# A change to a kernel

A Trainium2 kernel in Tile for eight cores. Each change is traced through the code before it is run; then its result is given, and at the end why.

## The inputs

From the reference program:

~~~python
D_MODEL = 2048
BATCH = 1
SEQ = 512
DEPTH = 1
CHUNK = 64
N_MIXERS = 2
N_RWKV = (DEPTH + N_MIXERS - 1) // N_MIXERS
N_MAMBA = DEPTH // N_MIXERS
RWKV_HEAD = 64
RWKV_HEADS = D_MODEL // RWKV_HEAD
LORA_DECAY = 96
LORA_ICLR = 96
LORA_VALUE = 64
LORA_GATE = 256
GN_EPS = 64e-5
SSM_INNER = 2 * D_MODEL
SSM_HEAD = 64
SSM_HEADS = SSM_INNER // SSM_HEAD
SSM_GROUPS = 8
SSM_HPG = SSM_HEADS // SSM_GROUPS
SSM_STATE = 128
SSM_CONV = 4
SSM_BC = SSM_GROUPS * SSM_STATE
SSM_CONV_DIM = SSM_INNER + 2 * SSM_BC
SSM_PROJ = SSM_INNER + SSM_CONV_DIM + SSM_HEADS
FFN_HIDDEN = 5504
FFN_CONV = 3
RMS_EPS = 1e-6
N_MOD = 6
kernel_name = "rwkv7_mamba2_convffn_sandwich_adaln_trunk"
~~~

## The kernel

This version passes the check below. Parts that the changes do not touch are left out, as marked.

~~~python
from contextlib import ExitStack
import ml_dtypes
import numpy as np
import concourse.bass as bass
from concourse import mybir
F = mybir.dt.float32
BF = mybir.dt.bfloat16
A = mybir.AluOpType
ACT = mybir.ActivationFunctionType
GROUPS = [list(range(8))]
ALL = ("core_a", "core_b", "hbm")
D = 2048
T = 512
EXPM05 = 0.6065306597126334
PSUM = bass.MemoryType.PSUM
def input_shard_spec():
    c2 = (None, ALL)
    return {
        "norm_mix_pre": c2,
        "norm_mix_post": c2,
        "norm_ffn_pre": c2,
        "norm_ffn_post": c2,
# ... lines 23 to 39 left out
def _consts():
    bf = ml_dtypes.bfloat16
    p = np.arange(128)
    ident = np.eye(128, dtype=np.float32)
# ... lines 44 to 46 left out
    bd32 = same.astype(np.float32)
# ... lines 48 to 52 left out
    low = (i[:, None] > j[None, :]).astype(np.float32)
    up = (i[:, None] < j[None, :]).astype(np.float32)
    id32 = (i[:, None] == j[None, :]).astype(np.float32)
    seg = np.ones((128, 512), np.float32)
    seg[:, 0::32] = 0.0
    cf = np.concatenate([low, up, id32, bd32, seg, np.ones((128, 128), np.float32)], 1).astype(np.float32)
    sel = np.zeros((8, 8, 64), np.float32)
    for r in range(8):
        sel[r, r] = 1.0
    return cb, cf, sel.reshape(8, 512)
def kernel(tc, ins, outs):
    nc = tc.nc
    V, S, G, PE = nc.vector, nc.scalar, nc.gpsimd, nc.tensor
    out = outs[0]
    rid = nc.sync.partition_id()
# ... lines 68 to 70 left out
    sel_d = nc.inline_tensor(sel_np, name="cst_s")
    root = ExitStack()
    def pool(name, bufs=1, space=None, stack=root, side="left"):
        if space is None:
            return stack.enter_context(tc.tile_pool(name=name, bufs=bufs, side=side))
        return stack.enter_context(tc.tile_pool(name=name, bufs=bufs, space=space))
    with root:
        cp = pool("cst")
        cb = cp.tile([128, cb_np.shape[1]], BF, name="cb")
        cf = cp.tile([128, cf_np.shape[1]], F, name="cf")
        ident = cb[:, 0:128]
# ... lines 82 to 85 left out
        low, up, id32 = cf[:, 0:32], cf[:, 32:64], cf[:, 64:96]
        bd32 = cf[:, 96:224]
        seg = cf[:, 224:736]
        onesf = cf[:, 736:864]
        wp = pool("wts")
        w_o = wp.tile([128, 2, D], BF, name="w_o")
        w_out = wp.tile([128, 6, D], BF, name="w_out")
        mhalf = cp.tile([128, 1], F, name="mhalf")
        G.memset(mhalf[:], -0.5)
        crow = cp.tile([16, 128], BF, name="crow")
        nc.sync.dma_start(out=crow[:], in_=ins["c"].rearrange("o (k p) -> (o k) p", p=128))
        ph = ExitStack()
        px = ExitStack()
# ... lines 99 to 101 left out
        xp = pool("px", stack=px, side="right")
        sm = xp
        adab = sm.tile([1, 6, 256], BF, name="adab")
        adat = sm.tile([1, 6, 256], BF, name="adat")
        nrow = sm.tile([1, 4, 256], BF, name="nrow")
        sel = cp.tile([8, 8, 64], F, name="sel")
        nc.scalar.dma_start(out=sel[:], in_=sel_d[:].rearrange("p (r c) -> p r c", r=8))
        ada1 = xp.tile([128, 16, 2, 256], BF, name="ada1")
        ada_v = ins["ada_w"].rearrange("(k p) (j r c) -> r p k j c", p=128, j=6, r=8)
        for q in range(4):
            for j in range(2):
# ... lines 113 to 121 left out
        for i, n in enumerate(["norm_mix_pre", "norm_mix_post", "norm_ffn_pre", "norm_ffn_post"]):
            nc.scalar.dma_start(out=nrow[:, i, :], in_=ins[n][:, :])
        xs = []
        for tb in range(4):
            xt = xp.tile([128, D], BF, name=f"x{tb}")
            nc.sync.dma_start(out=xt[:], in_=ins["x"][0, tb * 128 : (tb + 1) * 128, :])
            xs.append(xt)
        nc.scalar.dma_start(out=cf[:], in_=cf_d[:])
        vrow = cp.tile([128, 128], BF, name="vrow")
        G.memset(vrow[:], 0.0)
# ... lines 132 to 135 left out
        frow = cp.tile([48, 128], BF, name="frow")
# ... lines 137 to 145 left out
        lw = hp_.tile([128, 16, 96], BF, name="lw")
        lwm = hp_.tile([128, 16, 96], BF, name="lwm")
# ... lines 148 to 151 left out
        w_rkv = hp_.tile([128, 16, 3, 256], BF, name="w_rkv")
# ... lines 153 to 156 left out
        w2 = hp_.tile([96, 256], BF, name="w2")
        a2 = hp_.tile([96, 256], BF, name="a2")
        g2 = hp_.tile([128, 2, 256], BF, name="g2")
# ... lines 160 to 167 left out
        ps_t = pool("ps_t", bufs=2, space=PSUM, stack=pa)
        sc = ExitStack()
        th = sm.tile([16, 128], F, name="th")
        S.activation(th[:], crow[:], ACT.Tanh, scale=0.5)
        V.scalar_tensor_tensor(th[:], th[:], 1.0, crow[:], op0=A.add, op1=A.mult)
        csl = sm.tile([16, 128], BF, name="csl")
        V.tensor_scalar(csl[:], th[:], 0.5, None, op0=A.mult)
        pst = ps_a.tile([128, 256], BF, name="pst")
        PE.transpose(pst[:, 0:16], csl[:], ident[0:16, 0:16])
        cT = cp.tile([128, 16], BF, name="cT")
        V.tensor_copy(cT[:], pst[:, 0:16])
        pst2 = ps_a.tile([128, 256], BF, name="pst2")
        PE.transpose(pst2[:, 0:128], vrow[:], ident)
        vT = cp.tile([128, 128], F, name="vT")
        V.tensor_copy(vT[:], pst2[:, 0:128])
        PE.transpose(pst2[:, 128:176], frow[:], ident[0:48, 0:48])
        fT = cp.tile([128, 48], F, name="fT")
# ... lines 185 to 187 left out
        hw0 = cp.tile([128, 2], F, name="hw0")
        V.tensor_scalar(hw0[:], w0T, 0.5, None, op0=A.mult)
        ha0 = cp.tile([128, 2], F, name="ha0")
        V.tensor_scalar(ha0[:], a0T, 0.5, None, op0=A.mult)
        omka = cp.tile([128, 2], F, name="omka")
        V.tensor_scalar(omka[:], kaT, -1.0, 1.0, op0=A.mult, op1=A.add)
        g1ps = ps_a.tile([1, 512], F, name="g1ps")
        for k in range(16):
            PE.matmul(g1ps[:], lhsT=cT[:, k : k + 1], rhs=ada1[:, k, :, :].rearrange("p j c -> p (j c)"), start=(k == 0), stop=(k == 15))
        badd = sm.tile([1, 6, 256], F, name="badd")
        V.tensor_tensor(badd[:], adab[:], adat[:], op=A.add)
        mrow = sm.tile([1, 2, 256], F, name="mrow")
        V.tensor_tensor(mrow[:], g1ps[:].rearrange("p (j c) -> p j c", j=2), badd[:, 0:2, :], op=A.add)
        srow = sm.tile([1, 2, 256], F, name="srow")
        V.scalar_tensor_tensor(srow[:, 0, :], mrow[:, 1, :], 1.0, nrow[:, 0, :], op0=A.add, op1=A.mult)
        V.tensor_copy(srow[:, 1, :], mrow[:, 0, :])
        grow = sm.tile([8, 512], F, name="grow")
        with tc.collective(replica_groups=GROUPS, shared_outs=[grow[:]], sems=1) as cc:
            inc = cc.remote_dma_broadcast_einops(
                grow[:], srow[:].rearrange("p j c -> p (j c)"), remote_sem=cc.sems[0], repeat="R p f -> S (R p) f")
            cc.wait_inc(cc.sems[0], inc, acquire=[grow[:]])
        hT = hp_.tile([128, 16, 520], BF, name="hT")
        xx = hp_.tile([128, 16, T], BF, name="xx")
        G.memset(hT[:, :, 0:8], 0.0)
        st = sm.tile([128, 8], F, name="st")
        junk = xp.tile([128, D], BF, name="junk")
        xns = []
        for tb in range(4):
            S.activation(junk[:], xs[tb][:], ACT.Square, accum_out=st[:, tb : tb + 1])
            V.tensor_scalar(st[:, 4 + tb : 5 + tb], st[:, tb : tb + 1], 1.0 / D, 1e-6, op0=A.mult, op1=A.add)
            G.tensor_tensor(st[:, 4 + tb : 5 + tb], st[:, 4 + tb : 5 + tb], mhalf[:], op=A.pow)
            V.tensor_scalar(xs[tb][:], xs[tb][:], st[:, 4 + tb : 5 + tb], None, op0=A.mult)
        for k in range(16):
            pt = ps_t.tile([128, T], BF, name="pt")
# ... lines 222 to 227 left out
        gps = ps_a.tile([128, 2, 2, 8], F, name="gps")
# ... lines 229 to 232 left out
        g1T = cp.tile([128, 2, 16], F, name="g1T")
# ... lines 234 to 239 left out
        a2p = pool("ada2", bufs=3, stack=px, side="right")
        g2ps = ps_a.tile([1, 1024], F, name="g2ps")
        for q in range(8):
            at = a2p.tile([128, 2, 4, 256], BF, name="at")
# ... lines 244 to 254 left out
        mrow2 = sm.tile([1, 4, 256], F, name="mrow2")
        V.tensor_tensor(mrow2[:], g2ps[:].rearrange("p (j c) -> p j c", j=4), badd[:, 2:6, :], op=A.add)
        srow2 = sm.tile([1, 4, 256], F, name="srow2")
# ... lines 258 to 261 left out
        grow2 = cp.tile([8, 1024], F, name="grow2")
        with tc.collective(replica_groups=GROUPS, shared_outs=[grow2[:]], sems=1) as cc:
            inc = cc.remote_dma_broadcast_einops(
                grow2[:], srow2[:].rearrange("p j c -> p (j c)"), remote_sem=cc.sems[0], repeat="R p f -> S (R p) f")
            cc.wait_inc(cc.sems[0], inc, acquire=[grow2[:]])
        pa.close()
        pb = ExitStack()
        ps_l = pool("ps_l", bufs=2, space=PSUM, stack=pb)
        ps_r = pool("ps_r", space=PSUM, stack=pb)
        plo = ps_l.tile([96, T], F, name="pl")
# ... lines 272 to 274 left out
        lsd = hp_.tile([96, T], BF, name="lsd")
# ... lines 276 to 279 left out
        lgw = hp_.tile([96, T], BF, name="lgw")
        lga = hp_.tile([96, T], BF, name="lga")
        lgg = hp_.tile([128, 2, T], BF, name="lgg")
        with tc.collective(replica_groups=GROUPS, shared_outs=[lgw[:], lga[:], lgg[:]], sems=1) as cc:
# ... lines 284 to 286 left out
            inc += cc.remote_dma_broadcast_einops(lgg[:], lsd[64:96, :], remote_sem=s0, repeat="R (h i) t -> S (R i) h t", sizes={"h": 2})
            cc.wait_inc(s0, inc, acquire=[lgw[:], lga[:], lgg[:]])
        ld = pp.tile([128, 2, T], F, name="ld")
        aT = pp.tile([128, 2, T], BF, name="aT")
        gT = pp.tile([128, 2, T], BF, name="gT")
        rT = pp.tile([128, 2, T], BF, name="rT")
        kT = pp.tile([128, 2, T], BF, name="kT")
        vvT = pp.tile([128, 2, T], BF, name="vvT")
        mp = pool("mix", bufs=3, stack=ph)
        prk = [[ps_r.tile([128, T], F, name=f"prk{j}{c}") for c in range(2)] for j in range(3)]
        for k in range(16):
            for j in range(3):
                t1 = mp.tile([128, T], BF, name="t1")
# ... lines 300 to 303 left out
        for c in range(2):
            cs_ = slice(c * 128, (c + 1) * 128)
            pz = ps_l.tile([128, T], F, name="pl")
            PE.matmul(pz[:], lhsT=w2[:, cs_], rhs=lgw[:], start=True, stop=True)
            S.activation(ld[:, c, :], pz[:], ACT.Tanh, scale=0.5, bias=hw0[:, c : c + 1])
            pz = ps_l.tile([128, T], F, name="pl")
            PE.matmul(pz[:], lhsT=a2[:, cs_], rhs=lga[:], start=True, stop=True)
            S.activation(aT[:, c, :], pz[:], ACT.Tanh, scale=0.5, bias=ha0[:, c : c + 1])
            pz = ps_l.tile([128, T], F, name="pl")
# ... lines 313 to 325 left out
        sp = pool("scan", stack=scs)
# ... lines 327 to 331 left out
        def big(name, dt=BF):
            p_ = sp if name in ("rh", "rk", "yb", "yc2", "rs_", "ybf") else sp1
            return p_.tile([128, 2, T], dt, name=name)
# ... lines 335 to 343 left out
        pcs = sp1.tile([128, 2, 16], F, name="pcs")
# ... lines 345 to 349 left out
        rn = big("rn", F)
        for c in range(2):
            pss = ps1.tile([128, T], F, name="p1")
            PE.matmul(pss[:], lhsT=ones_bd, rhs=sq[:, c, :], start=True, stop=True)
            S.activation(rn[:, c, :], pss[:], ACT.Sqrt)
        V.tensor_scalar(rn[:], rn[:], 1e-12, None, op0=A.max)
        V.reciprocal(rn[:], rn[:])
# ... lines 357 to 369 left out
        pcb = sp1.tile([128, 2, 16], BF, name="pcb")
# ... lines 371 to 378 left out
        arz = sp1.tile([128, 2, 2, 4, 2, 128], BF, name="arz")
        qz = sp.tile([128, 2, 2, T], BF, name="qz")
        mbd = sp.tile([128, 16, 2, 128], BF, name="mbd")
# ... lines 382 to 390 left out
        dp = sp.tile([128, 16, 2, 64], BF, name="dp")
# ... lines 392 to 396 left out
        x0 = sp.tile([128, 4, 2, 2, 128], BF, name="x0", tag="x0")
        for nm, srct in (("v", vvT), ("b", bp), ("k", kp), ("a", ah)):
            pt = ps1.tile([128, 4, 2, 128], BF, name="p1")
# ... lines 400 to 404 left out
            else:
                tk = sp.tile([128, 4, 2, 128], BF, name="tk_" + nm)
                S.activation(tk[:], pt[:], ACT.Copy)
                tok[nm] = tk
        lkr = sp.tile([128, 4, 2, 2, 384], BF, name="lkr")
        for tb in range(4):
            ts_ = slice(tb * 128, (tb + 1) * 128)
            for c in range(2):
                for par in range(2):
                    pk = ps1.tile([128, 384], F, name="p1")
# ... lines 415 to 417 left out
        lev = sp.tile([128, 4, 4, 96], F, name="lev0")
        pl0 = ps2.tile([128, 4, 4, 32], F, name="pl0")
        pl1 = ps2.tile([128, 4, 4, 32], F, name="pl1")
        for tb in range(4):
# ... lines 422 to 431 left out
        b16 = [128, 4, 4, 32]
        def bc16(m):
            return m.unsqueeze(1).unsqueeze(1).broadcast_to(b16)
        V.tensor_tensor(lev[:, :, :, 0:32], pl0[:], bc16(low), op=A.mult)
# ... lines 436 to 440 left out
        w_in = wip.tile([128, 16, 1392], BF, name="w_in")
# ... lines 442 to 451 left out
        tbd = sp.tile([128, 4, 4, 128], BF, name="tbd")
        for step in range(5):
            nx = sp.tile([128, 4, 4, 96], F, name="lev1" if step % 2 == 0 else "lev0")
            lv = psl.tile([128, 4, 512], F, name="lv")
            for r in range(4):
                rs = slice(32 * r, 32 * r + 32)
                lvr = lv[:, r, 0:384].rearrange("p (h x) -> p h x", h=4)
                for q in range(4):
                    qs = slice(32 * q, 32 * q + 32)
                    for h in range(4):
# ... lines 462 to 466 left out
                        PE.matmul(lvr[qs, h, 64:96], lhsT=id32[rs, :], rhs=u[:, 64:96], start=False, stop=True)
# ... lines 468 to 481 left out
        wu = sp.tile([128, 4, 2, 2, 128], BF, name="wu")
        for tb in range(4):
            pv = ps3.tile([128, 2, 2, 64], F, name="p3")
# ... lines 485 to 488 left out
        for tb in range(4):
            pw = ps3.tile([128, 2, 2, 128], F, name="p3")
# ... lines 491 to 494 left out
        for c in range(2):
            pq = ps3.tile([128, T], F, name="p3")
# ... lines 497 to 507 left out
        pM = psm.tile([128, 4, 512], F, name="pM")
        pN = psm.tile([128, 4, 512], F, name="pN")
        nt = sp.tile([128, 4, 4, 2, 64], F, name="nt")
# ... lines 511 to 534 left out
        yps = [psy.tile([128, T], F, name=f"y{c}") for c in range(2)]
        sal = sp.tile([128, 16, 2, 64], BF, name="sal")
        for ci in range(16):
            tb, cc_ = ci // 4, ci % 4
            if ci < 15:
                if ci == 0:
                    V.tensor_copy(sal[:, 1], nt[:, 0, 0])
                else:
                    pS = pss_.tile([128, 2, 64], F, name="pS")
# ... lines 544 to 556 left out
        yb, yc2 = big("yb"), big("yc2")
        rs_ = sp.tile([128, 2, T], F, name="rs_", tag="x0")
        ybf = big("ybf", F)
        for c in range(2):
            S.activation(yb[:, c, :], yps[c][:], ACT.Copy)
            pm = pss_.tile([128, T], F, name="pm")
# ... lines 563 to 565 left out
            pm = pss_.tile([128, T], F, name="pm")
            PE.matmul(pm[:], lhsT=mean_bd, rhs=yc2[:, c, :], start=True, stop=True)
            V.tensor_scalar(rs_[:, c, :], pm[:], 64e-5, None, op0=A.add)
            S.activation(rs_[:, c, :], rs_[:, c, :], ACT.Sqrt)
            V.reciprocal(rs_[:, c, :], rs_[:, c, :])
            V.tensor_tensor(ybf[:, c, :], ybf[:, c, :], rs_[:, c, :], op=A.mult)
            V.tensor_scalar(yb[:, c, :], ybf[:, c, :], lnw[:, c : c + 1], lnb[:, c : c + 1], op0=A.mult, op1=A.add)
            pm = pss_.tile([128, T], F, name="pm")
# ... lines 574 to 578 left out
        def reduce_scatter(dst, src):
            with tc.collective(replica_groups=GROUPS, shared_outs=[dst[:]], shared_ins=[src[:]], sems=1) as cc:
                inc = cc.remote_dma_broadcast_einops(
                    dst[:], src[:], remote_sem=cc.sems[0],
                    reduce="R (S p) b c -> S (p b) c", op=A.add)
                cc.wait_inc(cc.sems[0], inc, acquire=[dst[:]], acquire_for_writing=[src[:]])
        ptp = pool("part", side="right")
        part = ptp.tile([128, 4, D], BF, name="part")
        yr = ptp.tile([64, D], BF, name="yr")
        pho = ExitStack()
        pso = pool("pso", bufs=4, space=PSUM, stack=pho)
        for tb in range(4):
            ts_ = slice(tb * 128, (tb + 1) * 128)
            for n in range(4):
                po = pso.tile([128, 512], F, name="po")
                for c in range(2):
                    PE.matmul(po[:], lhsT=yb[:, c, ts_], rhs=w_o[:, c, n * 512 : (n + 1) * 512], start=(c == 0), stop=(c == 1))
                if n % 2:
                    S.activation(part[:, tb, n * 512 : (n + 1) * 512], po[:], ACT.Copy)
                else:
                    V.tensor_copy(part[:, tb, n * 512 : (n + 1) * 512], po[:])
        reduce_scatter(yr, part)
        scs.close()
        pps.close()
        ep = pool("ep")
        xr = ep.tile([64, D], BF, name="xr")
        xrv = ins["x"].rearrange("o (b r p) d -> r o b p d", b=4, r=8)
        for b in range(4):
            nc.sync.dma_start(out=xr[b::4, :], in_=xrv[bass.ds(rid, 1), 0, b, :, :].squeeze(0))
        gmb = ep.tile([64, 2, D], BF, name="gmb")
        g2T = ep.tile([128, 2, 16], F, name="g2T")
        for i, j in ((0, 0), (1, 3)):
            for n in range(4):
                po = pso.tile([128, 512], F, name="po")
                for h in range(2):
                    PE.matmul(po[0:64, h * 256 : h * 256 + 256], lhsT=sel[:, 2 * n + h, :], rhs=grow2[:, j * 256 : j * 256 + 256], start=True, stop=True)
                S.activation(gmb[:, i, n * 512 : (n + 1) * 512], po[0:64, :], ACT.Copy)
        po = pso.tile([128, 512], F, name="po")
        for i, j in ((0, 2), (1, 1)):
            for h in range(2):
                o = j * 256 + h * 128
                PE.transpose(po[:, i * 16 + h * 8 : i * 16 + h * 8 + 8], grow2[:, o : o + 128], id32[0:8, 0:8])
        V.tensor_copy(g2T[:].rearrange("p a (r h) -> p a h r", h=2), po[:, 0:32].rearrange("p (a h r) -> p a h r", a=2, h=2))
        pho.close()
        def rms_scale(dst, src, junk_t, cols):
            S.activation(junk_t[:], src[:], ACT.Square, accum_out=cols[:, 0:1])
            V.tensor_scalar(cols[:, 1:2], cols[:, 0:1], 1.0 / D, 1e-6, op0=A.mult, op1=A.add)
            G.tensor_tensor(cols[:, 1:2], cols[:, 1:2], mhalf[0:64, :], op=A.pow)
            V.tensor_scalar(dst[:], src[:], cols[:, 1:2], None, op0=A.mult)
        st2 = ep.tile([64, 8], F, name="st2")
        junk2 = ep.tile([64, D], BF, name="xo")
        t64 = ep.tile([64, D], F, name="t64", tag="t64")
        x1 = ep.tile([64, D], F, name="x1")
        xn2 = ep.tile([64, D], BF, name="xn2")
        rms_scale(t64, yr, junk2, st2[:, 0:2])
        V.tensor_tensor(t64[:], t64[:], gmb[:, 0, :], op=A.mult)
        V.tensor_tensor(x1[:], t64[:], xr[:], op=A.add)
        rms_scale(xn2, x1, junk2, st2[:, 2:4])
        pz_ = ExitStack()
        psz = pool("psz", space=PSUM, stack=pz_)
        ph2 = psz.tile([128, 16, 64], BF, name="ph2")
        for k in range(16):
            PE.transpose(ph2[:, k, :], xn2[:, k * 128 : (k + 1) * 128], ident[0:64, 0:64])
        h2s = ep.tile([128, 16, 64], BF, name="h2s")
        h2f = ep.tile([128, 16, 64], F, name="t64b", tag="t64")
        V.tensor_tensor(h2f[:], ph2[:], g2T[:, 0, :].unsqueeze(2).broadcast_to([128, 16, 64]), op=A.mult)
        V.tensor_tensor(
            h2s[:].rearrange("p k (b q) -> p k b q", b=4), h2f[:].rearrange("p k (q b) -> p k b q", b=4),
            g2T[:, 1, :].unsqueeze(2).unsqueeze(2).broadcast_to([128, 16, 4, 16]), op=A.add)
        h2a = ep.tile([128, 8, 16, 64], BF, name="h2a")
        with tc.collective(replica_groups=GROUPS, shared_outs=[h2a[:]], sems=1) as cc:
            inc = cc.remote_dma_broadcast_einops(
                h2a[:].rearrange("p r k t -> p r (k t)"), h2s[:].rearrange("p k t -> p (k t)"), remote_sem=cc.sems[0], repeat="R p f -> S p R f")
            cc.wait_inc(cc.sems[0], inc, acquire=[h2a[:]])
        pz_.close()
        ffs = ExitStack()
        fp = pool("ffn", bufs=2, stack=ffs)
        pfi = ExitStack()
        psu = pool("psu", bufs=3, space=PSUM, stack=pfi)
        psv = pool("psv", bufs=4, space=PSUM, stack=pfi)
        hid = ep.tile([128, 6, T], BF, name="hid")
        def h2rhs(k):
            return h2a[:, :, k, :].rearrange("p r (b q) -> p b r q", b=4)
        def conv(ps, n, s, j):
            u = fp.tile([128, 528], BF, name=f"u{s}")
            G.memset(u[0:n, 0:16], 0.0)
            S.activation(u[0:n, 16:528], ps, ACT.Copy)
            o = fp.tile([128, T], F, name=f"cv{s}")
            w = [fT[0:n, (s * 4 + t) * 6 + j : (s * 4 + t) * 6 + j + 1] for t in range(4)]
            V.tensor_scalar(o[0:n, :], u[0:n, 16:528], w[2], w[3], op0=A.mult, op1=A.add)
            V.scalar_tensor_tensor(o[0:n, :], u[0:n, 15:527], w[1], o[0:n, :], op0=A.mult, op1=A.add)
            V.scalar_tensor_tensor(o[0:n, :], u[0:n, 14:526], w[0], o[0:n, :], op0=A.mult, op1=A.add)
            return o
        for j in range(6):
# ... lines 673 to 678 left out
            for o, m in cols:
                pu = psu.tile([128, T], F, name="pu")
# ... lines 681 to 687 left out
            tg = fp.tile([128, T], F, name="tg")
# ... lines 689 to 691 left out
        for tb in range(4):
            ts_ = slice(tb * 128, (tb + 1) * 128)
            for nq in range(4):
                pv = psv.tile([128, 512], F, name="pv")
                for j in range(6):
                    n = 128 if j < 5 else 48
                    PE.matmul(pv[:], lhsT=hid[0:n, j, ts_], rhs=w_out[0:n, j, nq * 512 : (nq + 1) * 512], start=(j == 0), stop=(j == 5))
                if nq % 2:
                    S.activation(part[:, tb, nq * 512 : (nq + 1) * 512], pv[:], ACT.Copy)
                else:
                    V.tensor_copy(part[:, tb, nq * 512 : (nq + 1) * 512], pv[:])
        fr = ep.tile([64, D], BF, name="fr")
        reduce_scatter(fr, part)
        t64 = ep.tile([64, D], F, name="t64c", tag="t64")
        junk2 = ep.tile([64, D], BF, name="xo")
        rms_scale(t64, fr, junk2, st2[:, 4:6])
        V.tensor_tensor(t64[:], t64[:], gmb[:, 1, :], op=A.mult)
        xo = ep.tile([64, D], BF, name="xo")
        V.tensor_tensor(xo[:], t64[:], x1[:], op=A.add)
        pfi.close()
        ffs.close()
        finp = pool("finp")
        fin = finp.tile([64, 8, D], BF, name="fin")
        with tc.collective(replica_groups=GROUPS, shared_outs=[fin[:]], sems=1) as cc:
            inc = cc.remote_dma_broadcast_einops(fin[:], xo[:], remote_sem=cc.sems[0], repeat="R p f -> S p R f")
            cc.wait_inc(cc.sems[0], inc, acquire=[fin[:]])
        ov = out.rearrange("o (b r p) d -> o b p r d", b=4, r=8)
        for b in range(4):
            nc.sync.dma_start(out=ov[0, b], in_=fin[b::4, :, :])
~~~

## The check

Each version is built for the chip and then run in the instruction-level simulator with its race detector on. The run must end, and the outputs must be finite and agree with the reference within bounds. A version can fail by a data race, a semaphore race, a deadlock, NaN or inf, wrong values, a read of memory that it has not written, or a refusal by the build. The simulator fills memory that was never written with NaN and refuses most reads of bytes that still belong to an earlier tile. Tile gives a tile its slot at its first write; tiles of one tag take their slots in the order in which the code first writes them, while other ready work may be reordered; a deadlock over slots is found when the kernel is built.

## Change 1, to the kernel above

~~~diff
--- before.py
+++ after.py
@@ -55,10 +55,11 @@
     id32 = (i[:, None] == j[None, :]).astype(np.float32)
     seg = np.ones((128, 512), np.float32)
     seg[:, 0::32] = 0.0
-    cf = np.concatenate([low, up, id32, bd32, seg, np.ones((128, 128), np.float32)], 1).astype(np.float32)
-    sel = np.zeros((8, 8, 64), np.float32)
-    for r in range(8):
-        sel[r, r] = 1.0
+    cf = np.concatenate([low, up, id32, bd32, seg, (p[:, None] // 2 == p[None, :] // 2) / float(D)], 1).astype(np.float32)
+    sel = np.zeros((8, 4, 128), np.float32)
+    for n in range(4):
+        for q in range(128):
+            sel[4 * (q % 2) + n, n, q] = 1.0
     return cb, cf, sel.reshape(8, 512)
 def kernel(tc, ins, outs):
     nc = tc.nc
@@ -86,12 +87,15 @@
         low, up, id32 = cf[:, 0:32], cf[:, 32:64], cf[:, 64:96]
         bd32 = cf[:, 96:224]
         seg = cf[:, 224:736]
-        onesf = cf[:, 736:864]
+        pairm = cf[:, 736:864]
         wp = pool("wts")
         w_o = wp.tile([128, 2, D], BF, name="w_o")
         w_out = wp.tile([128, 6, D], BF, name="w_out")
         mhalf = cp.tile([128, 1], F, name="mhalf")
         G.memset(mhalf[:], -0.5)
+        b20 = cp.tile([128, 2], F, name="b20")
+        G.memset(b20[:, 0:1], 6.931471805599453)
+        G.memset(b20[:, 1:2], 64e-5)
         crow = cp.tile([16, 128], BF, name="crow")
         nc.sync.dma_start(out=crow[:], in_=ins["c"].rearrange("o (k p) -> (o k) p", p=128))
         ph = ExitStack()
@@ -104,9 +108,21 @@
         adab = sm.tile([1, 6, 256], BF, name="adab")
         adat = sm.tile([1, 6, 256], BF, name="adat")
         nrow = sm.tile([1, 4, 256], BF, name="nrow")
-        sel = cp.tile([8, 8, 64], F, name="sel")
-        nc.scalar.dma_start(out=sel[:], in_=sel_d[:].rearrange("p (r c) -> p r c", r=8))
-        ada1 = xp.tile([128, 16, 2, 256], BF, name="ada1")
+        sel = cp.tile([8, 4, 128], F, name="sel")
+        nc.scalar.dma_start(out=sel[:], in_=sel_d[:].rearrange("p (r c) -> p r c", r=4))
+        xs = [xp.tile([128, D], BF, name=f"x{tb}") for tb in range(4)]
+        th = sm.tile([16, 128], F, name="th")
+        csl = sm.tile([16, 128], BF, name="csl")
+        badd = sm.tile([1, 6, 256], F, name="badd")
+        mrow = sm.tile([1, 2, 256], F, name="mrow")
+        srow = sm.tile([1, 2, 256], F, name="srow")
+        grow = sm.tile([8, 512], F, name="grow")
+        st = sm.tile([128, 8], F, name="st")
+        mrow2 = sm.tile([1, 4, 256], F, name="mrow2")
+        srow2 = sm.tile([1, 4, 256], F, name="srow2")
+        pada = ExitStack()
+        adap = pool("adap", stack=pada, side="right")
+        ada1 = adap.tile([128, 16, 2, 256], BF, name="ada1")
         ada_v = ins["ada_w"].rearrange("(k p) (j r c) -> r p k j c", p=128, j=6, r=8)
         for q in range(4):
             for j in range(2):
@@ -121,11 +137,8 @@
         nc.sync.dma_start(out=adat[:], in_=tt_[bass.ds(rid, 1), :, :, :].squeeze(0))
         for i, n in enumerate(["norm_mix_pre", "norm_mix_post", "norm_ffn_pre", "norm_ffn_post"]):
             nc.scalar.dma_start(out=nrow[:, i, :], in_=ins[n][:, :])
-        xs = []
         for tb in range(4):
-            xt = xp.tile([128, D], BF, name=f"x{tb}")
-            nc.sync.dma_start(out=xt[:], in_=ins["x"][0, tb * 128 : (tb + 1) * 128, :])
-            xs.append(xt)
+            nc.sync.dma_start(out=xs[tb][:], in_=ins["x"][0, tb * 128 : (tb + 1) * 128, :])
         nc.scalar.dma_start(out=cf[:], in_=cf_d[:])
         vrow = cp.tile([128, 128], BF, name="vrow")
         G.memset(vrow[:], 0.0)
@@ -167,10 +180,8 @@
         ps_a = pool("ps_a", space=PSUM, stack=pa)
         ps_t = pool("ps_t", bufs=2, space=PSUM, stack=pa)
         sc = ExitStack()
-        th = sm.tile([16, 128], F, name="th")
         S.activation(th[:], crow[:], ACT.Tanh, scale=0.5)
         V.scalar_tensor_tensor(th[:], th[:], 1.0, crow[:], op0=A.add, op1=A.mult)
-        csl = sm.tile([16, 128], BF, name="csl")
         V.tensor_scalar(csl[:], th[:], 0.5, None, op0=A.mult)
         pst = ps_a.tile([128, 256], BF, name="pst")
         PE.transpose(pst[:, 0:16], csl[:], ident[0:16, 0:16])
@@ -194,14 +205,10 @@
         g1ps = ps_a.tile([1, 512], F, name="g1ps")
         for k in range(16):
             PE.matmul(g1ps[:], lhsT=cT[:, k : k + 1], rhs=ada1[:, k, :, :].rearrange("p j c -> p (j c)"), start=(k == 0), stop=(k == 15))
-        badd = sm.tile([1, 6, 256], F, name="badd")
         V.tensor_tensor(badd[:], adab[:], adat[:], op=A.add)
-        mrow = sm.tile([1, 2, 256], F, name="mrow")
         V.tensor_tensor(mrow[:], g1ps[:].rearrange("p (j c) -> p j c", j=2), badd[:, 0:2, :], op=A.add)
-        srow = sm.tile([1, 2, 256], F, name="srow")
         V.scalar_tensor_tensor(srow[:, 0, :], mrow[:, 1, :], 1.0, nrow[:, 0, :], op0=A.add, op1=A.mult)
         V.tensor_copy(srow[:, 1, :], mrow[:, 0, :])
-        grow = sm.tile([8, 512], F, name="grow")
         with tc.collective(replica_groups=GROUPS, shared_outs=[grow[:]], sems=1) as cc:
             inc = cc.remote_dma_broadcast_einops(
                 grow[:], srow[:].rearrange("p j c -> p (j c)"), remote_sem=cc.sems[0], repeat="R p f -> S (R p) f")
@@ -209,11 +216,8 @@
         hT = hp_.tile([128, 16, 520], BF, name="hT")
         xx = hp_.tile([128, 16, T], BF, name="xx")
         G.memset(hT[:, :, 0:8], 0.0)
-        st = sm.tile([128, 8], F, name="st")
-        junk = xp.tile([128, D], BF, name="junk")
-        xns = []
         for tb in range(4):
-            S.activation(junk[:], xs[tb][:], ACT.Square, accum_out=st[:, tb : tb + 1])
+            S.activation(xx[:, 4 * tb : 4 * tb + 4, :].rearrange("p a b -> p (a b)"), xs[tb][:], ACT.Square, accum_out=st[:, tb : tb + 1])
             V.tensor_scalar(st[:, 4 + tb : 5 + tb], st[:, tb : tb + 1], 1.0 / D, 1e-6, op0=A.mult, op1=A.add)
             G.tensor_tensor(st[:, 4 + tb : 5 + tb], st[:, 4 + tb : 5 + tb], mhalf[:], op=A.pow)
             V.tensor_scalar(xs[tb][:], xs[tb][:], st[:, 4 + tb : 5 + tb], None, op0=A.mult)
@@ -237,6 +241,7 @@
             V.tensor_tensor(xx[:, k, :], hT[:, k, 7:519], hT[:, k, 8:520], op=A.subtract)
         for off, m, w in ((0, 3, 12), (32, 4, 12), (64, 5, 32)):
             V.tensor_tensor(lwm[:, :, off : off + w], lw[:, :, off : off + w], muT[:, m, :].unsqueeze(2).broadcast_to([128, 16, w]), op=A.mult)
+        pada.close()
         a2p = pool("ada2", bufs=3, stack=px, side="right")
         g2ps = ps_a.tile([1, 1024], F, name="g2ps")
         for q in range(8):
@@ -252,9 +257,7 @@
         nc.sync.dma_start(out=w_o[:], in_=ins["rwkv_w_o"][0].rearrange("(k p) n -> p k n", p=128))
         nc.sync.dma_start(out=w_out[:, 0:5, :], in_=ins["ffn_w_out"][0, 0:640, :].rearrange("(k p) n -> p k n", p=128))
         nc.sync.dma_start(out=w_out[0:48, 5, :], in_=ins["ffn_w_out"][0, 640:688, :])
-        mrow2 = sm.tile([1, 4, 256], F, name="mrow2")
         V.tensor_tensor(mrow2[:], g2ps[:].rearrange("p (j c) -> p j c", j=4), badd[:, 2:6, :], op=A.add)
-        srow2 = sm.tile([1, 4, 256], F, name="srow2")
         V.tensor_tensor(srow2[:, 0, :], mrow2[:, 0, :], nrow[:, 1, :], op=A.mult)
         V.tensor_copy(srow2[:, 1, :], mrow2[:, 1, :])
         V.scalar_tensor_tensor(srow2[:, 2, :], mrow2[:, 2, :], 1.0, nrow[:, 2, :], op0=A.add, op1=A.mult)
@@ -264,6 +267,24 @@
             inc = cc.remote_dma_broadcast_einops(
                 grow2[:], srow2[:].rearrange("p j c -> p (j c)"), remote_sem=cc.sems[0], repeat="R p f -> S (R p) f")
             cc.wait_inc(cc.sems[0], inc, acquire=[grow2[:]])
+        gmb = cp.tile([128, 2, 1024], BF, name="gmb")
+        g2T = cp.tile([128, 2, 16], F, name="g2T")
+        for i, j in ((0, 0), (1, 3)):
+            for n2 in range(2):
+                po = ps_t.tile([128, 512], F, name="pt")
+                for h in range(2):
+                    PE.matmul(po[:, h * 256 : h * 256 + 256], lhsT=sel[:, 2 * n2 + h, :], rhs=grow2[:, j * 256 : j * 256 + 256], start=True, stop=True)
+                S.activation(gmb[:, i, n2 * 512 : (n2 + 1) * 512], po[:], ACT.Copy)
+        po = ps_t.tile([128, 512], F, name="pt")
+        for i, j in ((0, 2), (1, 1)):
+            for h in range(2):
+                o = j * 256 + h * 128
+                PE.transpose(po[:, i * 16 + h * 8 : i * 16 + h * 8 + 8], grow2[:, o : o + 128], id32[0:8, 0:8])
+        V.tensor_copy(g2T[:].rearrange("p a (r h) -> p a h r", h=2), po[:, 0:32].rearrange("p (a h r) -> p a h r", a=2, h=2))
+        xr = cp.tile([128, 1024], BF, name="xr")
+        xrv = ins["x"].rearrange("o (b r p) (h c) -> r o b (p h) c", b=4, r=8, h=2)
+        for b in range(4):
+            nc.sync.dma_start(out=xr[32 * b : 32 * b + 32, :], in_=xrv[bass.ds(rid, 1), 0, b, :, :].squeeze(0))
         pa.close()
         pb = ExitStack()
         ps_l = pool("ps_l", bufs=2, space=PSUM, stack=pb)
@@ -351,9 +372,9 @@
         for c in range(2):
             pss = ps1.tile([128, T], F, name="p1")
             PE.matmul(pss[:], lhsT=ones_bd, rhs=sq[:, c, :], start=True, stop=True)
-            S.activation(rn[:, c, :], pss[:], ACT.Sqrt)
-        V.tensor_scalar(rn[:], rn[:], 1e-12, None, op0=A.max)
-        V.reciprocal(rn[:], rn[:])
+            V.tensor_scalar(rn[:, c, :], pss[:], 1e-24, None, op0=A.max)
+        S.activation(rn[:], rn[:], ACT.Ln, scale=float(2.0**20))
+        S.activation(rn[:], rn[:], ACT.Exp, scale=-0.5, bias=b20[:, 0:1])
         kkn = big("kkn")
         V.tensor_tensor(kkn[:], kk0[:], rn[:], op=A.mult)
         k2 = big("k2")
@@ -388,7 +409,7 @@
             for c in range(2):
                 G.tensor_copy(arz[z, par, c, :, 0, :], ah[z, c, :].rearrange("p (t i) -> p t i", i=128))
                 S.activation(arz[z, par, c, :, 1, :], rh[z, c, :].rearrange("p (t i) -> p t i", i=128), ACT.Copy)
-        dp = sp.tile([128, 16, 2, 64], BF, name="dp")
+        dp = sp.tile([128, 16, 2, 64], BF, name="dp", tag="dp")
         for c in range(2):
             G.tensor_tensor(
                 dp[:, :, c, :], pcb[:, c, :].unsqueeze(2).broadcast_to([128, 16, 64]),
@@ -406,7 +427,7 @@
                 tk = sp.tile([128, 4, 2, 128], BF, name="tk_" + nm)
                 S.activation(tk[:], pt[:], ACT.Copy)
                 tok[nm] = tk
-        lkr = sp.tile([128, 4, 2, 2, 384], BF, name="lkr")
+        lkr = sp.tile([128, 4, 2, 2, 384], BF, name="lkr", tag="lkr")
         for tb in range(4):
             ts_ = slice(tb * 128, (tb + 1) * 128)
             for c in range(2):
@@ -415,7 +436,7 @@
                     PE.matmul(pk[:, 0:256], lhsT=kh[:, c, ts_], rhs=arz[:, par, c, tb].rearrange("p a i -> p (a i)"), start=True, stop=True)
                     PE.matmul(pk[:, 256:384], lhsT=bh[:, c, ts_], rhs=arz[:, par, c, tb, 1, :], start=True, stop=True)
                     V.tensor_tensor(lkr[:, tb, c, par, :], pk[:], m_k, op=A.mult)
-        lev = sp.tile([128, 4, 4, 96], F, name="lev0")
+        lev = sp.tile([128, 4, 4, 96], BF, name="lev0")
         pl0 = ps2.tile([128, 4, 4, 32], F, name="pl0")
         pl1 = ps2.tile([128, 4, 4, 32], F, name="pl1")
         for tb in range(4):
@@ -451,7 +472,7 @@
         psl = pool("psl", bufs=2, space=PSUM, stack=pd)
         tbd = sp.tile([128, 4, 4, 128], BF, name="tbd")
         for step in range(5):
-            nx = sp.tile([128, 4, 4, 96], F, name="lev1" if step % 2 == 0 else "lev0")
+            nx = sp.tile([128, 4, 4, 96], BF, name="lev1" if step % 2 == 0 else "lev0")
             lv = psl.tile([128, 4, 512], F, name="lv")
             for r in range(4):
                 rs = slice(32 * r, 32 * r + 32)
@@ -464,7 +485,7 @@
                             PE.matmul(lvr[qs, h, 0:32], lhsT=u[:, 32:64], rhs=u[:, 0:32], start=True, stop=True)
                             PE.matmul(lvr[qs, h, 32:64], lhsT=u[:, 0:32], rhs=u[:, 32:64], start=True, stop=True)
                         PE.matmul(lvr[qs, h, 64:96], lhsT=u[:, 0:32], rhs=u[:, 64:96], start=True, stop=False)
-                        PE.matmul(lvr[qs, h, 64:96], lhsT=id32[rs, :], rhs=u[:, 64:96], start=False, stop=True)
+                        PE.matmul(lvr[qs, h, 64:96], lhsT=ident[rs, rs], rhs=u[:, 64:96], start=False, stop=True)
                 if step < 4:
                     if r % 2:
                         S.activation(nx[:, r], lvr, ACT.Copy)
@@ -479,7 +500,7 @@
         pd.close()
         pe_ = ExitStack()
         ps3 = pool("ps3", bufs=2, space=PSUM, stack=pe_)
-        wu = sp.tile([128, 4, 2, 2, 128], BF, name="wu")
+        wu = sp.tile([128, 4, 2, 2, 128], BF, name="wu", tag="wu")
         for tb in range(4):
             pv = ps3.tile([128, 2, 2, 64], F, name="p3")
             for c in range(2):
@@ -533,7 +554,7 @@
         psy = pool("psy", bufs=1, space=PSUM, stack=pg)
         pss_ = pool("pss", bufs=2, space=PSUM, stack=pg)
         yps = [psy.tile([128, T], F, name=f"y{c}") for c in range(2)]
-        sal = sp.tile([128, 16, 2, 64], BF, name="sal")
+        sal = sp.tile([128, 16, 2, 64], BF, name="sal", tag="dp")
         for ci in range(16):
             tb, cc_ = ci // 4, ci % 4
             if ci < 15:
@@ -556,7 +577,7 @@
                     PE.matmul(yps[c][z, us], lhsT=sal[:, ci, c, :], rhs=qz[:, par, c, us], start=False, stop=(ci == 15), skip_group_check=True)
         yb, yc2 = big("yb"), big("yc2")
         rs_ = sp.tile([128, 2, T], F, name="rs_", tag="x0")
-        ybf = big("ybf", F)
+        ybf = sp.tile([128, 2, T], F, name="ybf", tag="wu")
         for c in range(2):
             S.activation(yb[:, c, :], yps[c][:], ACT.Copy)
             pm = pss_.tile([128, T], F, name="pm")
@@ -565,9 +586,8 @@
             V.tensor_tensor(yc2[:, c, :], ybf[:, c, :], ybf[:, c, :], op=A.mult)
             pm = pss_.tile([128, T], F, name="pm")
             PE.matmul(pm[:], lhsT=mean_bd, rhs=yc2[:, c, :], start=True, stop=True)
-            V.tensor_scalar(rs_[:, c, :], pm[:], 64e-5, None, op0=A.add)
-            S.activation(rs_[:, c, :], rs_[:, c, :], ACT.Sqrt)
-            V.reciprocal(rs_[:, c, :], rs_[:, c, :])
+            S.activation(rs_[:, c, :], pm[:], ACT.Ln, bias=b20[:, 1:2])
+            S.activation(rs_[:, c, :], rs_[:, c, :], ACT.Exp, scale=-0.5)
             V.tensor_tensor(ybf[:, c, :], ybf[:, c, :], rs_[:, c, :], op=A.mult)
             V.tensor_scalar(yb[:, c, :], ybf[:, c, :], lnw[:, c : c + 1], lnb[:, c : c + 1], op0=A.mult, op1=A.add)
             pm = pss_.tile([128, T], F, name="pm")
@@ -576,86 +596,81 @@
             V.tensor_tensor(yb[:, c, :], yb[:, c, :], rk[:, c, :], op=A.add)
             V.tensor_tensor(yb[:, c, :], yb[:, c, :], gT[:, c, :], op=A.mult)
         pg.close()
-        def reduce_scatter(dst, src):
-            with tc.collective(replica_groups=GROUPS, shared_outs=[dst[:]], shared_ins=[src[:]], sems=1) as cc:
-                inc = cc.remote_dma_broadcast_einops(
-                    dst[:], src[:], remote_sem=cc.sems[0],
-                    reduce="R (S p) b c -> S (p b) c", op=A.add)
-                cc.wait_inc(cc.sems[0], inc, acquire=[dst[:]], acquire_for_writing=[src[:]])
         ptp = pool("part", side="right")
         part = ptp.tile([128, 4, D], BF, name="part")
-        yr = ptp.tile([64, D], BF, name="yr")
+        rc = sp.tile([128, 8, 1024], BF, name="rc", tag="lkr")
         pho = ExitStack()
         pso = pool("pso", bufs=4, space=PSUM, stack=pho)
-        for tb in range(4):
-            ts_ = slice(tb * 128, (tb + 1) * 128)
-            for n in range(4):
-                po = pso.tile([128, 512], F, name="po")
-                for c in range(2):
-                    PE.matmul(po[:], lhsT=yb[:, c, ts_], rhs=w_o[:, c, n * 512 : (n + 1) * 512], start=(c == 0), stop=(c == 1))
-                if n % 2:
-                    S.activation(part[:, tb, n * 512 : (n + 1) * 512], po[:], ACT.Copy)
-                else:
-                    V.tensor_copy(part[:, tb, n * 512 : (n + 1) * 512], po[:])
-        reduce_scatter(yr, part)
+        psq = pool("psq", space=PSUM, stack=pho)
+        with tc.collective(replica_groups=GROUPS, shared_outs=[rc[:]], sems=4) as cc:
+            for tb in range(4):
+                ts_ = slice(tb * 128, (tb + 1) * 128)
+                for n in range(4):
+                    po = pso.tile([128, 512], F, name="po")
+                    for c in range(2):
+                        PE.matmul(po[:], lhsT=yb[:, c, ts_], rhs=w_o[:, c, n * 512 : (n + 1) * 512], start=(c == 0), stop=(c == 1))
+                    if n % 2:
+                        S.activation(part[:, tb, n * 512 : (n + 1) * 512], po[:], ACT.Copy)
+                    else:
+                        V.tensor_copy(part[:, tb, n * 512 : (n + 1) * 512], po[:])
+                rows = slice(32 * tb, 32 * tb + 32)
+                inc = cc.remote_dma_broadcast_einops(
+                    rc[rows], part[:, tb, :], remote_sem=cc.sems[tb],
+                    rearrange="R (S p) (h c) -> S (p h) R c", sizes={"h": 2, "S": 8})
+                cc.wait_inc(cc.sems[tb], inc, acquire=[rc[rows]])
+        pacc = psq.tile([128, 1024], F, name="pacc")
+        for hb in range(2):
+            hs = slice(512 * hb, 512 * hb + 512)
+            for r in range(8):
+                PE.matmul(pacc[:, hs], lhsT=ident, rhs=rc[:, r, hs], start=(r == 0), stop=(r == 7))
         scs.close()
         pps.close()
         ep = pool("ep")
-        xr = ep.tile([64, D], BF, name="xr")
-        xrv = ins["x"].rearrange("o (b r p) d -> r o b p d", b=4, r=8)
-        for b in range(4):
-            nc.sync.dma_start(out=xr[b::4, :], in_=xrv[bass.ds(rid, 1), 0, b, :, :].squeeze(0))
-        gmb = ep.tile([64, 2, D], BF, name="gmb")
-        g2T = ep.tile([128, 2, 16], F, name="g2T")
-        for i, j in ((0, 0), (1, 3)):
-            for n in range(4):
-                po = pso.tile([128, 512], F, name="po")
-                for h in range(2):
-                    PE.matmul(po[0:64, h * 256 : h * 256 + 256], lhsT=sel[:, 2 * n + h, :], rhs=grow2[:, j * 256 : j * 256 + 256], start=True, stop=True)
-                S.activation(gmb[:, i, n * 512 : (n + 1) * 512], po[0:64, :], ACT.Copy)
-        po = pso.tile([128, 512], F, name="po")
-        for i, j in ((0, 2), (1, 1)):
-            for h in range(2):
-                o = j * 256 + h * 128
-                PE.transpose(po[:, i * 16 + h * 8 : i * 16 + h * 8 + 8], grow2[:, o : o + 128], id32[0:8, 0:8])
-        V.tensor_copy(g2T[:].rearrange("p a (r h) -> p a h r", h=2), po[:, 0:32].rearrange("p (a h r) -> p a h r", a=2, h=2))
-        pho.close()
-        def rms_scale(dst, src, junk_t, cols):
-            S.activation(junk_t[:], src[:], ACT.Square, accum_out=cols[:, 0:1])
-            V.tensor_scalar(cols[:, 1:2], cols[:, 0:1], 1.0 / D, 1e-6, op0=A.mult, op1=A.add)
-            G.tensor_tensor(cols[:, 1:2], cols[:, 1:2], mhalf[0:64, :], op=A.pow)
-            V.tensor_scalar(dst[:], src[:], cols[:, 1:2], None, op0=A.mult)
-        st2 = ep.tile([64, 8], F, name="st2")
-        junk2 = ep.tile([64, D], BF, name="xo")
-        t64 = ep.tile([64, D], F, name="t64", tag="t64")
-        x1 = ep.tile([64, D], F, name="x1")
-        xn2 = ep.tile([64, D], BF, name="xn2")
-        rms_scale(t64, yr, junk2, st2[:, 0:2])
-        V.tensor_tensor(t64[:], t64[:], gmb[:, 0, :], op=A.mult)
-        V.tensor_tensor(x1[:], t64[:], xr[:], op=A.add)
-        rms_scale(xn2, x1, junk2, st2[:, 2:4])
-        pz_ = ExitStack()
-        psz = pool("psz", space=PSUM, stack=pz_)
-        ph2 = psz.tile([128, 16, 64], BF, name="ph2")
-        for k in range(16):
-            PE.transpose(ph2[:, k, :], xn2[:, k * 128 : (k + 1) * 128], ident[0:64, 0:64])
+        st2 = cp.tile([128, 16], F, name="st2")
+        def rstd(dst, sums, pr, z):
+            n_ = len(sums)
+            for i, col in enumerate(sums):
+                PE.matmul(pr, lhsT=pairm[z, z], rhs=col, start=(i == 0), stop=(i == n_ - 1))
+            V.tensor_scalar(dst, pr, 1e-6, None, op0=A.add)
+            G.tensor_tensor(dst, dst, mhalf[z, :], op=A.pow)
+        allp = slice(0, 128)
+        junk2 = ep.tile([128, 1024], BF, name="junk2")
+        uu = ep.tile([128, 1024], F, name="uu")
+        x1 = ep.tile([128, 1024], F, name="x1")
+        xn2 = ep.tile([128, 1024], BF, name="xn2")
+        prs = psq.tile([128, 4], F, name="prs")
+        for hb in range(2):
+            hs = slice(512 * hb, 512 * hb + 512)
+            S.activation(junk2[:, hs], pacc[:, hs], ACT.Square, accum_out=st2[:, hb : hb + 1])
+            V.tensor_tensor(uu[:, hs], pacc[:, hs], gmb[:, 0, hs], op=A.mult)
+        rstd(st2[:, 2:3], [st2[:, 0:1], st2[:, 1:2]], prs[:, 0:1], allp)
+        for hb in range(2):
+            hs = slice(512 * hb, 512 * hb + 512)
+            V.scalar_tensor_tensor(x1[:, hs], uu[:, hs], st2[:, 2:3], xr[:, hs], op0=A.mult, op1=A.add)
+            S.activation(junk2[:, hs], x1[:, hs], ACT.Square, accum_out=st2[:, 3 + hb : 4 + hb])
+        rstd(st2[:, 5:6], [st2[:, 3:4], st2[:, 4:5]], prs[:, 1:2], allp)
+        ph2 = psq.tile([128, 8, 128], BF, name="ph2")
         h2s = ep.tile([128, 16, 64], BF, name="h2s")
-        h2f = ep.tile([128, 16, 64], F, name="t64b", tag="t64")
-        V.tensor_tensor(h2f[:], ph2[:], g2T[:, 0, :].unsqueeze(2).broadcast_to([128, 16, 64]), op=A.mult)
-        V.tensor_tensor(
-            h2s[:].rearrange("p k (b q) -> p k b q", b=4), h2f[:].rearrange("p k (q b) -> p k b q", b=4),
-            g2T[:, 1, :].unsqueeze(2).unsqueeze(2).broadcast_to([128, 16, 4, 16]), op=A.add)
         h2a = ep.tile([128, 8, 16, 64], BF, name="h2a")
         with tc.collective(replica_groups=GROUPS, shared_outs=[h2a[:]], sems=1) as cc:
+            for hb in range(2):
+                hs = slice(512 * hb, 512 * hb + 512)
+                V.tensor_scalar(xn2[:, hs], x1[:, hs], st2[:, 5:6], None, op0=A.mult)
+                for kk in range(4 * hb, 4 * hb + 4):
+                    PE.transpose(ph2[:, kk, :], xn2[:, kk * 128 : (kk + 1) * 128], ident)
+                for kk in range(4 * hb, 4 * hb + 4):
+                    V.tensor_scalar(h2s[:, kk, :], ph2[:, kk, 0::2], g2T[:, 0, kk : kk + 1], g2T[:, 1, kk : kk + 1], op0=A.mult, op1=A.add)
+                    S.activation(h2s[:, 8 + kk, :], ph2[:, kk, 1::2], ACT.Identity, scale=g2T[:, 0, 8 + kk : 9 + kk], bias=g2T[:, 1, 8 + kk : 9 + kk])
             inc = cc.remote_dma_broadcast_einops(
                 h2a[:].rearrange("p r k t -> p r (k t)"), h2s[:].rearrange("p k t -> p (k t)"), remote_sem=cc.sems[0], repeat="R p f -> S p R f")
             cc.wait_inc(cc.sems[0], inc, acquire=[h2a[:]])
-        pz_.close()
+        pho.close()
         ffs = ExitStack()
         fp = pool("ffn", bufs=2, stack=ffs)
         pfi = ExitStack()
         psu = pool("psu", bufs=3, space=PSUM, stack=pfi)
         psv = pool("psv", bufs=4, space=PSUM, stack=pfi)
+        psp = pool("psp", space=PSUM, stack=pfi)
         hid = ep.tile([128, 6, T], BF, name="hid")
         def h2rhs(k):
             return h2a[:, :, k, :].rearrange("p r (b q) -> p b r q", b=4)
@@ -689,32 +704,40 @@
             S.activation(tg[0:n, :], cg[0:n, :], ACT.Tanh, scale=0.5)
             V.scalar_tensor_tensor(tg[0:n, :], tg[0:n, :], 1.0, cg[0:n, :], op0=A.add, op1=A.mult)
             V.scalar_tensor_tensor(hid[0:n, j, :], tg[0:n, :], 0.5, cv[0:n, :], op0=A.mult, op1=A.mult)
-        for tb in range(4):
-            ts_ = slice(tb * 128, (tb + 1) * 128)
-            for nq in range(4):
-                pv = psv.tile([128, 512], F, name="pv")
-                for j in range(6):
-                    n = 128 if j < 5 else 48
-                    PE.matmul(pv[:], lhsT=hid[0:n, j, ts_], rhs=w_out[0:n, j, nq * 512 : (nq + 1) * 512], start=(j == 0), stop=(j == 5))
-                if nq % 2:
-                    S.activation(part[:, tb, nq * 512 : (nq + 1) * 512], pv[:], ACT.Copy)
-                else:
-                    V.tensor_copy(part[:, tb, nq * 512 : (nq + 1) * 512], pv[:])
-        fr = ep.tile([64, D], BF, name="fr")
-        reduce_scatter(fr, part)
-        t64 = ep.tile([64, D], F, name="t64c", tag="t64")
-        junk2 = ep.tile([64, D], BF, name="xo")
-        rms_scale(t64, fr, junk2, st2[:, 4:6])
-        V.tensor_tensor(t64[:], t64[:], gmb[:, 1, :], op=A.mult)
-        xo = ep.tile([64, D], BF, name="xo")
-        V.tensor_tensor(xo[:], t64[:], x1[:], op=A.add)
+        fr = ep.tile([128, 1024], BF, name="fr")
+        fin = ep.tile([128, 8, 1024], BF, name="fin")
+        xo = ep.tile([128, 1024], BF, name="xo")
+        pr4 = psp.tile([128, 4], F, name="pr4")
+        ov = out.rearrange("o (b r p) (h c) -> o b (p h) r c", b=4, r=8, h=2)
+        def finish_rows(tb, cc):
+            z = slice(32 * tb, 32 * tb + 32)
+            S.activation(junk2[z, :], fr[z, :], ACT.Square, accum_out=st2[z, 6:7])
+            V.tensor_tensor(uu[z, :], fr[z, :], gmb[z, 1, :], op=A.mult)
+            rstd(st2[z, 7:8], [st2[z, 6:7]], pr4[z, tb : tb + 1], z)
+            V.scalar_tensor_tensor(xo[z, :], uu[z, :], st2[z, 7:8], x1[z, :], op0=A.mult, op1=A.add)
+            inc = cc.remote_dma_broadcast_einops(fin[z], xo[z, :], remote_sem=cc.sems[4 + tb], repeat="R p f -> S p R f")
+            cc.wait_inc(cc.sems[4 + tb], inc, acquire=[fin[z]])
+        with tc.collective(replica_groups=GROUPS, shared_outs=[fr[:], fin[:]], shared_ins=[part[:]], sems=8) as cc:
+            for tb in range(4):
+                ts_ = slice(tb * 128, (tb + 1) * 128)
+                rows = slice(32 * tb, 32 * tb + 32)
+                for nq in range(4):
+                    pv = psv.tile([128, 512], F, name="pv")
+                    for j in range(6):
+                        n = 128 if j < 5 else 48
+                        PE.matmul(pv[:], lhsT=hid[0:n, j, ts_], rhs=w_out[0:n, j, nq * 512 : (nq + 1) * 512], start=(j == 0), stop=(j == 5))
+                    if nq % 2:
+                        S.activation(part[:, tb, nq * 512 : (nq + 1) * 512], pv[:], ACT.Copy)
+                    else:
+                        V.tensor_copy(part[:, tb, nq * 512 : (nq + 1) * 512], pv[:])
+                inc = cc.remote_dma_broadcast_einops(
+                    fr[rows, :], part[:, tb, :], remote_sem=cc.sems[tb],
+                    reduce="R (S p) (h c) -> S (p h) c", sizes={"h": 2, "S": 8}, op=A.add)
+                cc.wait_inc(cc.sems[tb], inc, acquire=[fr[rows, :]], acquire_for_writing=[part[:, tb, :]])
+                if tb > 0:
+                    finish_rows(tb - 1, cc)
+            finish_rows(3, cc)
+        for b in range(4):
+            nc.sync.dma_start(out=ov[0, b], in_=fin[32 * b : 32 * b + 32])
         pfi.close()
         ffs.close()
-        finp = pool("finp")
-        fin = finp.tile([64, 8, D], BF, name="fin")
-        with tc.collective(replica_groups=GROUPS, shared_outs=[fin[:]], sems=1) as cc:
-            inc = cc.remote_dma_broadcast_einops(fin[:], xo[:], remote_sem=cc.sems[0], repeat="R p f -> S p R f")
-            cc.wait_inc(cc.sems[0], inc, acquire=[fin[:]])
-        ov = out.rearrange("o (b r p) d -> o b p r d", b=4, r=8)
-        for b in range(4):
-            nc.sync.dma_start(out=ov[0, b], in_=fin[b::4, :, :])
~~~

### Trace

1. Hunks in order.
- Constants: `sel` becomes [8,4,128] and the ones block becomes `pairm`. `b20` is added.
- Phase a: tiles move earlier, `ada1` goes to pool `adap`, `xx` replaces `junk`, `pada.close()` comes before `a2p`. `gmb`, `g2T`, `xr` move to `cp`, and their PSUM to `ps_t` tag "pt".
- Scan: `rn` and `rs_` use Ln/Exp, `lev` is BF with `ident[rs, rs]`, tags "dp", "lkr", "wu" are shared.
- First reduction: a push into `rc` on 4 semaphores, PE sum in `pacc`. Norms run on [128,1024].
- FFN tail: one collective, 8 semaphores, covers `part` writes, four reduces and four broadcasts. `fin` moves to `ep`.

2. `sel`: row `4 * (q % 2) + n` at partition q. For q=1, n2=1, h=1, n=3, row 7. Odd partitions hold columns 1024 up, and n2=1, h=1 is columns 768–1023 of that half, so global 1792–2047, the block of rank 7. For q=0, n=0 row 0. The flat size 4·128 = 512 matches `sel.reshape(8, 512)`.

3. `xr`: `(b r p) (h c) -> r o b (p h) c` has p=16, h=2; strides 2048 and 1024 merge into 32 rows. Partition 32b+2p+h agrees with `q % 2`. The four DMAs fill rows 0–31, 32–63, 64–95 and 96–127.

4. Phase-a PSUM: "pt" was [128,512] BF, 1 KiB padded to a bank; the F tile is 2 KiB, still one bank. No bank is added. Each `po` receives two single-shot matmuls in disjoint columns; a later `start` clears bits, not data, as the Trainium skill's PSUM page states.

5. `adap` closes after the code that reads `ada1` (the `g1ps` loop). The `at` tiles then take those bytes under Tile's release tracking. `xx` as Square's output is [128,2048] per tb, and `xx[:, k, :]` is later fully overwritten by the subtract. Every moved small tile still has its writer before its reader.

6. `rn`: clamp 1e-24 equals the square of the old 1e-12 clamp. exp(−0.5·ln(2^20·x) + 10 ln 2) = x^−0.5. Smallest Ln input is about 1e-18, finite. `b20[:, 0:1]` is memset before use, as is column 1. For `rs_`, Ln(pm + 64e-5) has a positive argument. NaN does not arise here.

7. `lev` BF: does a matmul mix dtypes? `lhsT=ident[rs, rs]` is BF, and so is `u` if it slices `lev`/`nx`; its definition is left out. Diagonal block of the identity is I32. Accumulation stays in fp32 PSUM and `tbd` was already BF, so the extra rounding appears moderate.

8. Shared tags. "wu": 4·2·2·128·2 = 4096 B against `ybf` 2·512·4 = 4096 B; `ybf` is first written after the ci loop. "lkr": 12288 B grows to 16384 B for `rc`, first written after `pg.close()`. "dp": `sal[:, 1]` is written at ci=0, so a later read of `dp` that depends on `sal` would lock. The reads of `dp` are left out; no guess is made. `sp` changes by −4096 −4096 +4096 −6144, while `cp` gains about 6.3 KiB.

9. PSUM in the reduction: `pso` 4, `pacc` 2, `prs` 1, `ph2` 1, total 8. FFN: `psu` 3, `psv` 4, `psp` 1, total 8. Whether `pps` holds PSUM is left out.

10. Push into `rc`: for tb=0 source `part[:, 0, :]`, S=8, p=16, h=2, destination rows 0–31, R on the free axis. tb=3 fills rows 96–127. Each tb has its own semaphore, so no increment of another block can satisfy a wait. Is `part` rewritten while a push still reads it? The FFN writes depend on `hid`, thence `h2a`, which needs every peer's `h2s`, which needs that peer's complete `rc`, including this core's four blocks. That chain closes it.

11. Norm arithmetic: `pairm` sums partitions 2i and 2i+1 and divides by 2048; two accumulations add both 512-column halves. `ph2[:, kk, 0::2]` is half 0, chunk kk; `1::2` is chunk 8+kk; token order 16b+p matches `(b q)`. The output view `(p h) r c` matches `fin[32 * b : 32 * b + 32]`. `rstd` with z uses row and column tile 32tb, a different quadrant each trip. All operands suit their engines; GpSimd touches only `st2` and `mhalf`.

12. FFN collective. Old order: all `part` writes, then `with tc.collective(... shared_ins=[src[:]]`, then a reduce, then `wait_inc(... acquire_for_writing=[src[:]])`. New order: the `with` opens with `shared_ins=[part[:]]`, and inside it trip tb writes `part[:, tb, ...]` and issues the reduce. Who reads `part`? The pattern `R (S p) (h c) -> S (p h) c` drops R, so destination S combines eight cores' parts. Old `yr` and `fr` were never zeroed, so an accumulate onto the destination is not how it worked. Listing the source as shared, and reacquiring it for writing after the wait, marks it as memory that peers read.

13. Then what orders core 1's write of `part[:, 0, :]` before core 0's reduce reads it? Core 0's local copies of block 0 depend on its own matmuls, not on core 1's write of that block. Entry into the collective on core 1 now precedes core 1's copies, so an entry signal vouches for the old `part` contents. For tb=1, `cc.wait_inc(cc.sems[0], inc, ...)` tells that block 0 was reduced everywhere; it does not tell that a peer has copied block 1. The same holds at tb=3: `sems[2]` says nothing of block 3. `finish_rows` for an earlier tb adds `sems[4 + tb]`, again about earlier rows.

14. Could the reduce itself synchronise on the source per call? No printed line shows such a signal, and the Trainium skill does not say. The `rc` collective has no `shared_ins` and pushes local data, so its in-collective writes are safe; the FFN one differs on exactly that point.

15. Remaining: `fr` and `fin` are disjoint by rows, each with its own semaphore; `xo[z]` is written once. The final stores follow all four `fin` waits.

16. Weighing. The arithmetic, bank counts and tag sizes close as far as printed lines allow. The first fault expected is the in-collective write of `part` against a peer's reduce read with no ordering between them, reported as a data race. It rests on the reduce reading remote sources, which step 12 supports but no line states; a per-call handshake would turn this into a pass. The forecast is a data race, with a pass as the main alternative.

Verdict before the run: it fails with a data race (chance of passing: 36 in 100).

### Result

The version failed with a data race.

~~~text
concourse.bass_interp.WorkerRaceCondition: Worker process crashed during simulation: 1 (exit code 1), 2 (exit code 1), 3 (exit code 1), 4 (exit code 1), 5 (exit code 1), 6 (exit code 1), 7 (exit code 1), 8 (exit code 1)
Worker 1 raised bass_rust.RaceCondition: Multi-core race on part_2920: prior op issued by core 0, current op issued by core 6 (detected on core 0)
READ(part_2920) without proper synchronization with prior op WRITE(part_2920) which is core 0 DVE instruction #345, but this READ is only synchronized with core 0 DVE instructions through #296.
Prior Instruction I-3402 : DVE TensorCopy wait:S[PE_88]>=2236 out=[dt.bfloat16@part_2920_set:[[8192, 128], [1, 512]]] in=[dt.float32@pv_3395_set:[[512, 128], [1, 512]]]  update:S[DVE_88]++1 layer=timed_kernel
Current Instruction I-3427 :  PL RemoteDMABroadcastHostgenTriggerAnt wait:S[monotonic_255]>=R[Pool_monotonic_255_cnt] out=[dt.bfloat16@fr_3389_set:[[1024, 32], [1, 1024]]] in=[dt.bfloat16@part_2920_set:[[8192, 128], [1, 2048]]] contiguous_bytes=2048 remote_sem=101 remote_sem_name=collective_0_88 local_sem_update=SyncUpdate(sync_type='semaphore', id=109, ant_name='DMAHOSTGEN0_88', update_mode='sem-add-imm', update_value=16, update_reg=None) src_stride_d=4194304 src_stride_i=262144 src_stride_j=2048 dst_stride_s=0 dst_stride_i=524288 dst_stride_j=262144 dim_i=16 dim_j=2 dst_shared=False cce=1 cc [cut]
Prior Instruction Traceback:
File "kernel.py", line 732, in kernel
V.tensor_copy(part[:, tb, nq * 512 : (nq + 1) * 512], pv[:])
Current Instruction Traceback:
File "kernel.py", line 733, in kernel
inc = cc.remote_dma_broadcast_einops(
~~~

## Trying a fix

Step 13 found it: core 0's DVE copy #345 into `part_2920` (I-3402, line 732) is unordered with core 6's pull I-3427 into `fr_3389`, synchronised with core 0's DVE only through #296. The `with` must open after every copy; hoisting the copy loop supplies that.

~~~diff
--- before.py
+++ after.py
@@ -718,17 +718,18 @@
             inc = cc.remote_dma_broadcast_einops(fin[z], xo[z, :], remote_sem=cc.sems[4 + tb], repeat="R p f -> S p R f")
             cc.wait_inc(cc.sems[4 + tb], inc, acquire=[fin[z]])
+        for tb in range(4):
+            ts_ = slice(tb * 128, (tb + 1) * 128)
+            for nq in range(4):
+                pv = psv.tile([128, 512], F, name="pv")
+                for j in range(6):
+                    n = 128 if j < 5 else 48
+                    PE.matmul(pv[:], lhsT=hid[0:n, j, ts_], rhs=w_out[0:n, j, nq * 512 : (nq + 1) * 512], start=(j == 0), stop=(j == 5))
+                if nq % 2:
+                    S.activation(part[:, tb, nq * 512 : (nq + 1) * 512], pv[:], ACT.Copy)
+                else:
+                    V.tensor_copy(part[:, tb, nq * 512 : (nq + 1) * 512], pv[:])
         with tc.collective(replica_groups=GROUPS, shared_outs=[fr[:], fin[:]], shared_ins=[part[:]], sems=8) as cc:
             for tb in range(4):
-                ts_ = slice(tb * 128, (tb + 1) * 128)
                 rows = slice(32 * tb, 32 * tb + 32)
-                for nq in range(4):
-                    pv = psv.tile([128, 512], F, name="pv")
-                    for j in range(6):
-                        n = 128 if j < 5 else 48
-                        PE.matmul(pv[:], lhsT=hid[0:n, j, ts_], rhs=w_out[0:n, j, nq * 512 : (nq + 1) * 512], start=(j == 0), stop=(j == 5))
-                    if nq % 2:
-                        S.activation(part[:, tb, nq * 512 : (nq + 1) * 512], pv[:], ACT.Copy)
-                    else:
-                        V.tensor_copy(part[:, tb, nq * 512 : (nq + 1) * 512], pv[:])
                 inc = cc.remote_dma_broadcast_einops(
                     fr[rows, :], part[:, tb, :], remote_sem=cc.sems[tb],
~~~

With every copy ahead of the `with`, entry with `shared_ins=[part[:]]` vouches for the finished source, as in the old `reduce_scatter`. The four reduces and four broadcasts stay, one semaphore each. Tiles, tags and space are unchanged, and `pv` still has four banks, freed by its copies. A fault in the finishing rows or a value bound missed by the BF `lev` could have been hidden; both appear less likely than a pass. Chance of passing: 76 in 100.

The patched version passed the check.

The run confirms that copies finished before the opening remove the race and that no second fault shows; the patched version was not run on a chip. The fault is cured with more order than needed. "The `with` must open after every copy" is too strong: with one collective per block, each needs only its own block's copies first. Given up is the overlap of one block's reduce and finishing rows with later blocks' matmuls.

## Why change 1 failed

A broadcast with `reduce=` pulls from the peers' sources, so the owner's writes have to be ordered before those reads. Here only the opening of the collective that lists the source in `shared_ins` could give that order, and it came before the writes. The rule comes from how a `reduce=` broadcast reads and from the detector's message. Before the change, `reduce_scatter` opened its collective after all the copies into `part`.

On a chip this would do harm: a core running ahead could sum the stale first-reduction contents of a slower peer's `part`, and no printed line prevents it (not run).

The trace in hindsight. Steps 12 and 13 decided it.

Step 13 errs in "tells that block 0 was reduced everywhere". `sems[0]` counts reads of this core's own block 0 and says nothing of the reads of other sources, and `wait_inc` executes nothing by default.

Step 4 errs in "Each `po` receives two single-shot matmuls". That holds for the four `gmb` tiles; the last `po` receives four transposes, also in disjoint columns, so the conclusion stands.

Step 8 errs in "`cp` gains about 6.3 KiB". `gmb` 4096, `xr` 2048, `g2T` 128, `st2` 64 and `b20` 8 make 6344 B, about 6.2 KiB.

The doubt in step 14 is settled: no per-call handshake covers the source. Steps 7, 8 and 9 leave `u`, the reads of `dp` and `pps` open, resting on left-out lines; the patched version keeps those parts and passed.

To carry over. When copies into a buffer move inside a collective that peers read with `reduce=`, check that the collective listing it in `shared_ins` opens after the owner's writes to what it lists, or that another signal, sent after those writes, orders every peer's read behind them; a wait on an earlier block's semaphore says nothing about a peer's later writes.
